# Two-layer forward pass with retention, linear recurrence, attention and MLPs

A Trainium2 kernel in raw Bass, and a series of changes to it. Each change is traced through the code, then its result is given.

The kernel multiplies the activations by 89 weight blocks of 512 columns, and `run_slots` walks them in slots: slot b runs the products of block b, save where `WOVEN_ORDER` trades two halves with a neighbouring slot, and the post-processing of block b − 1. The sync engine loads weight units into `raw`, the scalar engine copies halves into `w_hi`, the vector engine writes the remainders into `w_lo`, and both are rings of four halves. The tensor engine adds three products per k-tile and token tile into `acc[:, b % 2, tt, :]`. Finished blocks are evacuated, those in `TURNED` are transposed through `bank` or `turn`, and these become the next stationary operands or the inputs of the recurrence, retention and attention. Semaphores alone order the engines, and their expected counts come from tables such as `N_TURNED` and `N_SUMS`.

## The inputs

The reference program's inputs, by name, type and shape:

~~~text
x: float32 [1, 256, 2048]
norm_mix_w: float32 [2, 2048]
norm_mlp_w: float32 [2, 2048]
final_norm_w: float32 [2048]
hyb_w_in: float32 [1, 2048, 6144]
ret_norm_w: float32 [1, 1024]
lru_conv_w: float32 [1, 4, 1024]
lru_conv_b: float32 [1, 1024]
lru_w_a: float32 [1, 8, 128, 128]
lru_b_a: float32 [1, 1024]
lru_w_x: float32 [1, 8, 128, 128]
lru_b_x: float32 [1, 1024]
lru_lambda: float32 [1, 1024]
hyb_w_out: float32 [1, 2048, 2048]
attn_w_qkv: float32 [1, 2048, 2560]
attn_sinks: float32 [1, 32]
attn_w_out: float32 [1, 2048, 2048]
mlp_w_up: float32 [2, 2048, 8192]
mlp_w_down: float32 [2, 8192, 2048]
~~~

## The kernel

This version passes the check below. Parts that the changes do not touch are left out, as marked.

~~~python
from contextlib import ExitStack
import numpy as np
import concourse.bass as bass
from concourse import mybir
from concourse.alu_op_type import AluOpType as ALU
ACT = mybir.ActivationFunctionType
F32 = mybir.dt.float32
F32R = mybir.dt.float32r
AX_X = mybir.AxisListType.X
P = 128
QUAD = 32
QUADRANTS = P // QUAD
D_MODEL = 2048
SEQ = 256
TT = SEQ // P
KT = D_MODEL // P
NB = 512
COLS = D_MODEL // NB
FF = 4 * D_MODEL
CHUNKS = FF // D_MODEL
CHUNK = 64
EPS = 1e-6
RET_HEADS = 8
RET_DK = 128
HG = NB // RET_DK
LRU_BLOCKS = 8
LG = LRU_BLOCKS // 2
TAPS = 4
LRU_C = 8.0
GELU_2C = 2.0 * float(np.sqrt(2.0 / np.pi))
HD = 64
GROUP = 8
KV = 4
PAIRS = GROUP // 2
SCALE = HD ** -0.5
MASKED = -1e30
DECAY_W = SEQ + P
UNITS = 4
HALVES = 8
RING = 4
AHEAD = 4
MIX_IN = [("xb", 0), ("gate", 0), ("q", 0), ("k", 0), ("v", 0), ("g", 0),
          ("xb", 1), ("gate", 1), ("q", 1), ("k", 1), ("v", 1), ("g", 1)]
MIX_COL = {"q": 0, "k": 2, "v": 4, "g": 6, "xb": 8, "gate": 10}
RESIDUAL = [("res", j) for j in range(COLS)]
# ... lines 46 to 51 left out
BLOCKS = (MIX_IN + RESIDUAL + mlp_blocks("res")
          + [("kv", 0)] + [("aq", g) for g in range(KV)] + RESIDUAL + mlp_blocks("fin"))
NBLK = len(BLOCKS)
# ... lines 55 to 57 left out
ATT_OUT0 = QKV0 + 1 + KV
MLP1 = ATT_OUT0 + COLS
PERIOD = 2 * COLS
NORM_OF = [0] * MIX_OUT0 + [None] * COLS + [1] * 32 + [2] * (1 + KV) + [None] * COLS + [3] * 32
BY_ACT = {"xb", "gate", "q", "k", "v", "g", "kv", "aq", "up"}
TURNED = {"xb", "gate", "q", "k", "g", "kv", "aq", "up", "res"}
BY_QUADRANT = {"up", "res"}
SPLIT = {"g", "up", "res"}
PLAIN = TURNED - SPLIT
FROM_STAGE = {"xb", "gate", "kv", "aq"}
TURN_AT = {"aq": 0, "q": 4, "k": 4, "g": 4, "xb": 2, "gate": 2, "kv": 2}
QUADRANTS_AT = {"up": {1: 4, 2: 6, 3: 6}, "res": {1: 4, 2: 6, 3: 6}}
STATIONARY_STARTS = ({MIX_OUT0, MLP0, QKV0, ATT_OUT0, MLP1}
                     | {m + PERIOD * c + COLS for m in (MLP0, MLP1) for c in range(CHUNKS)})
WOVEN = ({MIX_OUT0, QKV0, ATT_OUT0}
         | {m + COLS * n for m in (MLP0, MLP1) for n in range(2 * CHUNKS)})
WOVEN_ORDER = ([(0, k) for k in range(6)] + [(1, 0), (1, 1), (0, 6), (0, 7)]
               + [(1, k) for k in range(2, 8)])
# ... lines 76 to 81 left out
def late(b):
    return 2 if b in WOVEN else 0
LRU_IN_SLOT = {2: 0, 3: 1, 4: 2, 5: 3, 8: 4, 9: 5, 10: 6, 11: 7}
LRU_BEFORE = {2: 4, 4: 6, 5: 8}
def lru_steps(b, k):
    return [(LRU_IN_SLOT[b - d], d * HALVES + k) for d in (1, 0) if b - d in LRU_IN_SLOT]
ATT_LATE = 1
def total(kinds, each):
    out = [0]
    for kind, _ in BLOCKS:
        out.append(out[-1] + (each if kind in kinds else 0))
    return out
INIT_HALVES = 2 * COLS
N_EVAC_ACT = total(BY_ACT, TT)
N_EVAC_DVE = total({"res", "down", "fin"}, TT)
N_TURNED = total(TURNED, 2)
N_SPLIT = total(SPLIT, 2)
def out_at(kind, b):
    return (max(QUADRANTS_AT[kind]) if kind in BY_QUADRANT else TURN_AT[kind]) + 1 + late(b)
N_SQUARED = total({"up"}, TT)
N_SUMS = total({"res", "fin"}, TT)
class Slot:
    def __init__(self, b, i=None):
        self.b, self.i = b, i
    def plus(self, start, per):
        return start if self.i is None else self.i * per + start
    def halves(self, n):
        return self.plus(self.b * HALVES + n, PERIOD * HALVES)
    def count(self, table, at, more=0):
        x = self.b + at
        per = table[x + PERIOD] - table[x] if self.i is not None else 0
        return self.plus(table[x] + more, per)
def run_slots(engine, body):
    def line(first, last):
        for b in range(first, last):
            body(Slot(b))
    line(0, MLP0 + 1)
    with engine.Fori(0, CHUNKS - 1) as i:
        for b in range(MLP0 + 1, MLP0 + 1 + PERIOD):
            body(Slot(b, i))
    line(MLP0 + 1 + PERIOD * (CHUNKS - 1), MLP1 + 1)
    with engine.Fori(0, CHUNKS - 1) as i:
        for b in range(MLP1 + 1, MLP1 + 1 + PERIOD):
            body(Slot(b, i))
    line(MLP1 + 1 + PERIOD * (CHUNKS - 1), NBLK + 1)
def row_groups(b):
    return [0, 2, 3, 1] if MIX_OUT0 <= b < MIX_OUT0 + COLS else [0, 1, 2, 3]
def rope_table():
    half = RET_DK // 2
    freqs = (np.float32(10000.0) ** (-np.arange(half, dtype=np.float32) / np.float32(half))).astype(np.float32)
    ang = np.arange(SEQ, dtype=np.float32)[:, None] * freqs[None, :]
    return np.concatenate([np.cos(ang), np.sin(ang)], axis=1).astype(np.float32)
# ... lines 134 to 139 left out
def build(nc, t):
    ctx = ExitStack()
    with ctx:
        def sb(name, shape, dt=F32):
            return ctx.enter_context(nc.sbuf_tensor(name, shape, dt))
        def sem(name):
            return ctx.enter_context(nc.semaphore(name))
# ... lines 147 to 166 left out
        AREA = 12300
# ... lines 168 to 214 left out
        acc = ctx.enter_context(nc.psum_tensor("acc", [P, 2, TT, NB], F32))
        bank = ctx.enter_context(nc.psum_tensor("bank", [P, 4, NB], F32))
# ... lines 217 to 275 left out
        probs_turned = sem("probs_turned")
        probs_t_ready = sem("probs_t_ready")
        att_done = sem("att_done")
        att_hi = sem("att_hi")
        att_lo = sem("att_lo")
        weighted = sem("weighted")
        y0_ready = sem("y0_ready")
        y1_ready = sem("y1_ready")
        stored = sem("stored")
        V_NORM = [0, KT, 2 * KT, 3 * KT]
        V_RET, V_CONV = 4 * KT, 4 * KT + 8
        V_CB, V_BA, V_BX, V_LAM = V_CONV + 32, V_CONV + 40, V_CONV + 48, V_CONV + 56
        def vec(c):
            return vecs[:, c:c + 1]
        def next_norm(b):
            return {MIX_OUT0: 1, MLP0: 2, ATT_OUT0: 3, MLP1: 4}[
                max(s for s in (MIX_OUT0, MLP0, ATT_OUT0, MLP1) if s <= b)]
# ... lines 293 to 296 left out
        def target(b):
            kind, j = BLOCKS[b]
            if kind == "up":
                return b_hi, b_lo, COLS * j, None
            if kind == "g":
                return b_hi, b_lo, HG * j, V_RET + HG * j
            return a_hi, a_lo, COLS * j, V_NORM[next_norm(b)] + COLS * j
        block = ctx.enter_context(nc.Block())
        @block.sync
        def _(sp):
            x_dram = t["x"].rearrange("a (t p) d -> p (a t) d", p=P)
            sp.dma_start(ident[:, :], t["ident"]).then_inc(ident_loaded, 16)
            def load_x(j):
                sp.dma_start(x[:, :, j * NB:(j + 1) * NB], x_dram[:, :, j * NB:(j + 1) * NB]).then_inc(x_loaded[j], 16)
            def load(slot, view):
                for q in range(UNITS):
                    b, k = piece(slot.b, 2 * q)
                    if slot.b == 0:
                        load_x(q)
                    else:
                        sp.wait_ge(lo_ready, slot.halves(2 * q + 2 - HALVES))
                    sp.dma_start(raw[:, q], view(row_groups(b)[k // 2], b - slot.b)).then_inc(raw_loaded[q], 16)
            def units(w):
                return w.rearrange("(g k p) (c n) -> c g p k n", p=P, k=KT // UNITS, n=NB)
            w_in = units(t["hyb_w_in"][0])
            for b, (kind, j) in enumerate(MIX_IN):
                load(Slot(b), lambda g, d: w_in[MIX_COL[kind] + j, g])
            w_out = units(t["hyb_w_out"][0])
            for j in range(COLS):
                load(Slot(MIX_OUT0 + j), lambda g, d: w_out[j + d, g])
            def load_mlp(layer, first):
                up = units(t["mlp_w_up"][layer])
                down = t["mlp_w_down"][layer].rearrange(
                    "(c g k p) (j n) -> c j g p k n", p=P, k=KT // UNITS, g=UNITS, n=NB)
                with sp.Fori(0, CHUNKS - 1) as c:
                    for j in range(COLS):
                        load(Slot(first + j, c), lambda g, d: up[c * COLS + j + d, g])
                    for j in range(COLS):
                        load(Slot(first + COLS + j, c), lambda g, d: down[c, j + d, g])
                c = CHUNKS - 1
                for j in range(COLS):
                    load(Slot(first + PERIOD * c + j), lambda g, d: up[c * COLS + j + d, g])
                for j in range(COLS):
                    load(Slot(first + PERIOD * c + COLS + j), lambda g, d: down[c, j + d, g])
            load_mlp(0, MLP0)
            w_qkv = units(t["attn_w_qkv"][0])
            qkv = [KV] + list(range(KV))
            for n in range(len(qkv)):
                load(Slot(QKV0 + n), lambda g, d: w_qkv[qkv[n + d], g])
            w_att = units(t["attn_w_out"][0])
            for j in range(COLS):
                load(Slot(ATT_OUT0 + j), lambda g, d: w_att[j + d, g])
            load_mlp(1, MLP1)
            y_dram = t["out"].rearrange("a (t p) d -> p (a t) d", p=P)
            for j in range(COLS):
                sp.wait_ge(y0_ready, j + 1)
                sp.wait_ge(y1_ready, j + 1)
                sp.dma_start(y_dram[:, :, j * NB:(j + 1) * NB], x[:, :, j * NB:(j + 1) * NB]).then_inc(stored, 16)
            sp.wait_ge(stored, 16 * COLS)
        @block.gpsimd
        def _(pool):
            nc.gpsimd.memset(xb_t[:, :, 0:TAPS - 1], 0.0).then_inc(zeroed, 1)
            rows = [("norm_mlp_w", 0, KT), ("norm_mix_w", 1, 2 * KT), ("norm_mlp_w", 1, 3 * KT)]
            for name, layer, r0 in rows:
                pool.dma_start(vec_rows[r0:r0 + KT, 0, :],
                               t[name][layer].rearrange("(k p) -> k p", p=P)).then_inc(vecs_loaded, 16)
            for name, r0, n in (("ret_norm_w", 0, 8), ("lru_conv_w", 8, 32), ("lru_conv_b", 40, 8),
                                ("lru_b_a", 48, 8), ("lru_b_x", 56, 8), ("lru_lambda", 64, 8)):
                src = t[name][0]
                src = src.rearrange("w (k p) -> (w k) p", p=P) if name == "lru_conv_w" else \
                    src.rearrange("(k p) -> k p", p=P)
                pool.dma_start(vec_rows[r0:r0 + n, 1, :], src).then_inc(vecs_loaded, 16)
            pool.dma_start(rope[:, :, :], t["rope"].rearrange("(t p) d -> p t d", p=P)).then_inc(rope_loaded, 16)
            def load_gate_w(half):
                for m, name in enumerate(("lru_w_a", "lru_w_x")):
                    pool.dma_start(gate_w[:, m], t[name][0, half * LG:(half + 1) * LG].rearrange(
                        "n c d -> c n d")).then_inc(gate_w_loaded, 16)
            def load_decay(half):
                pool.dma_start(decay[:, :, :], t["decay"][half * HG:(half + 1) * HG].rearrange(
                    "h p j -> p h j")).then_inc(decay_loaded, 16)
            pool.wait_ge(x_loaded[COLS - 1], 16)
            load_gate_w(0)
            load_decay(0)
            links = [0]
            def link(ins):
                links[0] += 1
                ins.then_inc(pool_chain, 1)
                pool.wait_ge(pool_chain, links[0])
            for n in range(LRU_BLOCKS):
                if n == LG:
                    pool.wait_ge(gates_done, LG)
                    load_gate_w(1)
                    pool.wait_ge(ret_decayed, HG)
                    load_decay(1)
                pool.wait_ge(turned_out, INIT_HALVES + N_TURNED[1 + 6 * (n // LG) + 1])
                if n > 0:
                    pool.wait_ge(lru_done, n)
                g = gate_t[:, n % LG, :]
                link(nc.gpsimd.tensor_tensor(gel[:, :], g, g, ALU.mult))
                link(nc.gpsimd.tensor_scalar(gel[:, :], gel[:, :], 0.044715, 1.0, ALU.mult, ALU.add))
                nc.gpsimd.tensor_tensor(gel2[:, :], gel[:, :], g, ALU.mult).then_inc(poly_done, 1)
                pool.wait_ge(gelsig_done, n + 1)
                nc.gpsimd.tensor_tensor(gel2[:, :], gel[:, :], g, ALU.mult).then_inc(gelu_done, 1)
            pool.wait_ge(turned_out, INIT_HALVES + N_TURNED[MIX_OUT0])
            pool.dma_start(sink.rearrange("p g h -> p (g h)"), t["attn_sinks"][0].partition_broadcast(P)
                           ).then_inc(late_loaded, 16)
            pool.dma_start(final_w[:, :], t["final_norm_w"].partition_broadcast(P)).then_inc(final_loaded, 16)
        @block.scalar
        def _(act):
            def cut_hi(slot, n):
                d, h = divmod(n, HALVES)
                if slot.b * HALVES + n >= NBLK * HALVES:
                    return
                if h % 2 == 0:
                    act.wait_ge(raw_loaded[h // 2], slot.plus(16 * (slot.b + d + 1), 16 * PERIOD))
                if slot.b * HALVES + n >= RING:
                    act.wait_ge(half_used, slot.halves(n - RING + 1))
                nc.scalar.activation(w_hi[:, h % RING], raw[:, h // 2, 2 * (h % 2):2 * (h % 2) + 2, :],
                                     ACT.Copy).then_inc(hi_ready, 1)
            def turned_parts(hi, kt, scale, n_turned, n_banks, by_quadrant=False):
                act.wait_ge(turned, n_turned)
                src = (turn if by_quadrant else bank)[:, n_banks, :].rearrange("p (k s) -> p k s", k=2)
                if scale is None:
                    nc.scalar.activation(hi[:, kt:kt + 2, :], src, ACT.Copy).then_inc(turned_hi, 1)
                else:
                    nc.scalar.activation(hi[:, kt, :], src[:, 0, :], ACT.Copy, scale=vec(scale))
                    nc.scalar.activation(hi[:, kt + 1, :], src[:, 1, :], ACT.Copy,
                                         scale=vec(scale + 1)).then_inc(turned_hi, 1)
            def square_sums(norm, j):
                for tt in range(TT):
                    if (norm, j, tt) != (0, 0, 0):
                        act.wait_ge(summed, TT * (COLS * norm + j) + tt)
                    nc.scalar.activation(junk[:, :], x[:, tt, j * NB:(j + 1) * NB], ACT.Square,
                                         accum_out=sums[:, norm, tt, j:j + 1]).then_inc(summed, 1)
            def root(norm):
                act.wait_ge(ms_ready, norm + 1)
                nc.scalar.activation(rms[:, norm, :], ms[:, norm, :], ACT.Sqrt).then_inc(rms_ready, 1)
            def leave(slot, kind, j):
                b = slot.b - 1
                act.wait_ge(half_used, slot.halves(late(b)))
                norm = NORM_OF[b]
                act.wait_ge(rinv_ready, norm + 1)
                for tt in range(TT):
                    src = acc[:, b % 2, tt, :]
                    s = rinv[:, norm, tt:tt + 1]
                    if kind == "g":
                        nc.scalar.activation(sig_g[:, tt, :], src, ACT.Sigmoid, scale=s).then_inc(sig_g_done, 1)
                    if kind == "v":
                        ins = nc.scalar.activation(v_tok[:, tt, :], src, ACT.Copy, scale=s)
                    elif kind == "kv":
                        nc.scalar.activation(v_att[:, tt, :], src[:, KV * HD:], ACT.Copy, scale=s)
                        ins = nc.scalar.activation(
                            stage[:, tt, :].rearrange("p (g two d) -> p g two d", g=KV, two=2),
                            src[:, 0:KV * HD].rearrange("p (g d) -> p g d", g=KV).unsqueeze(2)
                            .broadcast_to([P, KV, 2, HD]), ACT.Copy, scale=s)
                    else:
                        ins = nc.scalar.activation(stage[:, tt, :], src, ACT.Relu if kind == "up" else ACT.Copy, scale=s)
                    ins.then_inc(evac_act, 1)
                if kind == "up":
                    for tt in range(TT):
                        act.wait_ge(evac_act, slot.count(N_EVAC_ACT, -1, tt + 1))
                        nc.scalar.activation(stage[:, tt, :], stage[:, tt, :], ACT.Square).then_inc(squared, 1)
            def lru(n, step):
                if step == 5:
                    act.wait_ge(gates_done, n + 1)
                    act.wait_ge(soft_ready, 1)
                    for m, col in enumerate((V_BA, V_BX)):
                        nc.scalar.activation(ri[:, m, :], bank[:, 3, m * SEQ:(m + 1) * SEQ], ACT.Sigmoid,
                                             bias=vec(col + n)).then_inc(sig_done, 1)
                    act.wait_ge(poly_done, n + 1)
                    nc.scalar.activation(gel[:, :], gel2[:, :], ACT.Sigmoid, scale=GELU_2C).then_inc(gelsig_done, 1)
                if step == 6:
# ... lines 469 to 479 left out
            def retention(half, k):
# ... lines 481 to 484 left out
                if k == 6:
                    act.wait_ge(ret_ms_ready, half + 1)
                    nc.scalar.activation(ret_ms[:, :], ret_ms[:, :], ACT.Sqrt).then_inc(ret_rms_ready, 1)
            def attention(g, k):
                for tt in range(TT) if k == 3 else ():
                    n = TT * g + tt
                    act.wait_ge(max_done, n + 1)
                    for h in range(GROUP):
                        s = bank[:, 2 - 2 * tt + h // PAIRS, P * (h % PAIRS):P * (h % PAIRS) + P]
                        nc.scalar.activation(probs[:, tt, h, :], s, ACT.Exp, scale=SCALE,
                                             bias=neg_m[:, tt, h:h + 1], accum_out=den[:, tt, h:h + 1])
                    nc.scalar.activation(den_s[:, tt, :], den_s[:, tt, :], ACT.Exp).then_inc(exp_done, 1)
                for tt in range(TT) if k == 6 + ATT_LATE else ():
                    act.wait_ge(att_done, TT * g + tt + 1)
                    nc.scalar.activation(b_hi[:, PAIRS * g:PAIRS * (g + 1), tt * P:(tt + 1) * P],
                                         bank[:, 2 - 2 * tt, :].rearrange("p (q s) -> p q s", q=PAIRS),
                                         ACT.Copy).then_inc(att_hi, 1)
            def post(slot, k):
                b = slot.b - 1
                if b < 0:
                    return
                kind, j = BLOCKS[b]
                if k == late(b) and kind in BY_ACT:
                    leave(slot, kind, j)
                if k == 1 + late(b) and kind in ("res", "fin"):
                    act.wait_ge(evac_dve, slot.count(N_EVAC_DVE, 0))
                    square_sums(next_norm(b), j)
                if kind in SPLIT and k == out_at(kind, b):
                    hi, _, kt, scale = target(b)
                    for m in range(2):
                        turned_parts(hi, kt + 2 * m, None if scale is None else scale + 2 * m,
                                     slot.count(N_TURNED, -1, INIT_HALVES + m + 1), m, kind in BY_QUADRANT)
                if k == 4 and kind == "res" and j == COLS - 1:
                    root(next_norm(b))
            act.dma_start(vec_rows[0:KT, 0, :],
                          t["norm_mix_w"][0].rearrange("(k p) -> k p", p=P)).then_inc(norm0_loaded, 16)
            act.wait_ge(vecs_ready, 1)
            def x_parts(j):
                for m in range(2):
                    turned_parts(a_hi, COLS * j + 2 * m, COLS * j + 2 * m, 2 * j + m + 1, 2 * (j % 2) + m)
# ... lines 525 to 535 left out
            def body(slot):
                for k in range(HALVES):
                    post(slot, k)
                    b = slot.b
                    if slot.i is None and b == 0:
                        first_slot(k)
                    if slot.i is None and b == 1 and k == 4:
                        act.wait_ge(vecs_ready, 2)
                        act.wait_ge(soft_abs, 1)
                        nc.scalar.activation(soft[:, 1, :], soft[:, 0, :], ACT.Exp, scale=-1.0).then_inc(soft_exp, 1)
                    if slot.i is None and b - 1 >= 0 and b - 1 < NBLK:
                        kind, j = BLOCKS[b - 1]
                        for n, step in lru_steps(b, k):
                            lru(n, step)
                        if kind == "v":
                            retention(j, k)
                        if kind == "aq":
                            attention(j, k)
                    cut_hi(slot, AHEAD + k)
            run_slots(act, body)
            root(4)
            act.wait_ge(rinv_ready, 5)
            for j in range(COLS):
                act.wait_ge(weighted, TT * (j + 1))
                xs = x[:, 1, j * NB:(j + 1) * NB]
                nc.scalar.activation(xs, xs, ACT.Copy, scale=rinv[:, 4, 1:2]).then_inc(y1_ready, 1)
        @block.vector
        def _(dve):
            links = [0]
            def link(ins):
                links[0] += 1
                ins.then_inc(chain, 1)
                dve.wait_ge(chain, links[0])
            def cut_lo(slot, n):
                h = n % HALVES
                if slot.b * HALVES + n >= NBLK * HALVES:
                    return
                dve.wait_ge(hi_ready, slot.halves(n + 1))
                nc.vector.tensor_tensor(w_lo[:, h % RING], raw[:, h // 2, 2 * (h % 2):2 * (h % 2) + 2, :],
                                        w_hi[:, h % RING].bitcast(F32), ALU.subtract).then_inc(lo_ready, 1)
            def turned_parts(hi, lo, kt, scale, n_split, n_banks, by_quadrant=False):
                dve.wait_ge(turned_hi, n_split)
                src = (turn if by_quadrant else bank)[:, n_banks, :].rearrange("p (k s) -> p k s", k=2)
                if scale is None:
                    nc.vector.tensor_tensor(lo[:, kt:kt + 2, :], src, hi[:, kt:kt + 2, :].bitcast(F32),
                                            ALU.subtract).then_inc(turned_out, 1)
                else:
                    for e in range(2):
                        ins = nc.vector.scalar_tensor_tensor(
                            lo[:, kt + e, :], src[:, e, :], vec(scale + e), hi[:, kt + e, :].bitcast(F32),
                            ALU.mult, ALU.subtract)
                    ins.then_inc(turned_out, 1)
            def mean_square(norm, n_sums):
                dve.wait_ge(summed, n_sums)
                link(nc.vector.tensor_reduce(ms[:, norm, :], sums[:, norm, :, :], AX_X, ALU.add))
                nc.vector.tensor_scalar(ms[:, norm, :], ms[:, norm, :], 1.0 / D_MODEL, EPS,
                                        ALU.mult, ALU.add).then_inc(ms_ready, 1)
            def weigh(j):
                dve.wait_ge(final_loaded, 16)
                for tt in range(TT):
                    dve.wait_ge(summed, N_SUMS[NBLK - COLS + j] + TT * COLS + tt + 1)
                    xs = x[:, tt, j * NB:(j + 1) * NB]
                    nc.vector.tensor_tensor(xs, xs, final_w[:, j * NB:(j + 1) * NB], ALU.mult).then_inc(weighted, 1)
            def inverse(norm):
                dve.wait_ge(rms_ready, norm + 1)
                nc.vector.reciprocal(rinv[:, norm, :], rms[:, norm, :]).then_inc(rinv_ready, 1)
# ... lines 602 to 685 left out
            def attention(g, k):
                def scores(tt):
                    return bank[:, 2 - 2 * tt:4 - 2 * tt, :].rearrange("p e (q s) -> p (e q) s", q=PAIRS)
                if k == 0:
                    if g > 0:
                        dve.wait_ge(att_lo, TT * g)
                    nc.vector.memset(scores(0)[0:CHUNK, :, 0:CHUNK], MASKED).then_inc(masked, 1)
                if k in (2, 3):
                    tt = k - 2
                    n = TT * g + tt
                    dve.wait_ge(scores_done, n + 1)
                    dve.wait_ge(late_loaded, 16)
                    link(nc.vector.tensor_reduce(mx[:, tt, :], scores(tt), AX_X, ALU.max))
                    by_e = sink[:, g, :].rearrange("p (q e) -> p e q", e=2)
                    m = mx[:, tt, :].rearrange("p (e q) -> p e q", e=2)
                    link(nc.vector.scalar_tensor_tensor(m, m, SCALE, by_e, ALU.mult, ALU.max))
                    nc.vector.tensor_tensor(den_s[:, tt, :].rearrange("p (e q) -> p e q", e=2), by_e, m, ALU.subtract)
                    nc.vector.tensor_scalar(neg_m[:, tt, :], mx[:, tt, :], -1.0, None,
                                            ALU.mult).then_inc(max_done, 1)
                for tt in range(TT) if k == 3 else ():
                    n = TT * g + tt
                    dve.wait_ge(exp_done, n + 1)
                    link(nc.vector.tensor_tensor(den_i[:, tt, :], den[:, tt, :], den_s[:, tt, :], ALU.add))
                    link(nc.vector.reciprocal(den_i[:, tt, :], den_i[:, tt, :]))
                    nc.vector.tensor_tensor(probs[:, tt], probs[:, tt],
                                            den_i[:, tt, :].unsqueeze(2).broadcast_to([P, GROUP, P]),
                                            ALU.mult).then_inc(probs_ready, 1)
                for tt in range(TT) if k == 4 + ATT_LATE else ():
                    n = TT * g + tt
                    dve.wait_ge(probs_turned, n + 1)
                    nc.vector.tensor_copy(probs_t[:, tt], scores(tt)).then_inc(probs_t_ready, 1)
                for tt in range(TT) if k == 6 + ATT_LATE else ():
                    dve.wait_ge(att_hi, TT * g + tt + 1)
                    to = slice(PAIRS * g, PAIRS * (g + 1)), slice(tt * P, (tt + 1) * P)
                    nc.vector.tensor_tensor(b_lo[:, to[0], to[1]],
                                            bank[:, 2 - 2 * tt, :].rearrange("p (q s) -> p q s", q=PAIRS),
                                            b_hi[:, to[0], to[1]].bitcast(F32), ALU.subtract).then_inc(att_lo, 1)
            def turn_quadrants(slot, k, kind, j):
                at = {tick + late(slot.b - 1): n for tick, n in QUADRANTS_AT[kind].items()}
                if k not in at:
                    return
                if k == min(at):
                    dve.wait_ge(turned_out, slot.count(N_TURNED, -1, INIT_HALVES))
                if k == min(at) and kind == "up":
                    dve.wait_ge(squared, slot.count(N_SQUARED, 0))
                if k == min(at) and kind == "res":
                    dve.wait_ge(evac_dve, slot.count(N_EVAC_DVE, 0))
                src = stage if kind == "up" else x[:, :, j * NB:(j + 1) * NB]
                src = src.rearrange("p t (k f c) -> p t k f c", k=COLS, f=QUADRANTS)
                dst = turn.rearrange("p m (k t a c) -> p t (m k) a c", k=2, t=TT, a=QUADRANTS)
                done = sum(n for tick, n in at.items() if tick < k)
                for n in range(done, done + at[k]):
                    a, f = divmod(n, QUADRANTS)
                    ins = nc.vector.transpose(dst[f * QUAD:(f + 1) * QUAD, :, :, a, :],
                                              src[a * QUAD:(a + 1) * QUAD, :, :, f, :])
                if k == max(at):
                    ins.then_inc(turned, 2)
            def plain_target(kind, j):
                if kind == "xb":
                    return lambda m: xb_t[:, 2 * m:2 * m + 2, TAPS - 1:]
                tile = {"gate": gate_t, "q": q_t, "k": k_t, "kv": kk_t, "aq": qq_t}[kind]
                return lambda m: tile[:, 2 * m:2 * m + 2, :]
            def post(slot, k):
                b = slot.b - 1
                if b < 0:
                    return
                kind, j = BLOCKS[b]
                if k == late(b) and kind in ("res", "down", "fin"):
                    dve.wait_ge(half_used, slot.halves(late(b)))
                    for tt in range(TT):
                        xs = x[:, tt, j * NB:(j + 1) * NB]
                        nc.vector.tensor_tensor(xs, xs, acc[:, b % 2, tt, :], ALU.add).then_inc(evac_dve, 1)
                if k == 1 + late(b):
                    if kind in "qk":
                        dve.wait_ge(rope_loaded, 16)
                        dve.wait_ge(evac_act, slot.count(N_EVAC_ACT, 0))
                        rotate()
                    if kind == "g":
                        for tt in range(TT):
                            dve.wait_ge(evac_act, slot.count(N_EVAC_ACT, -1, tt + 1))
                            link(nc.vector.tensor_tensor(turn[:, tt, :], stage[:, tt, :], sig_g[:, tt, :], ALU.mult))
                            nc.vector.tensor_tensor(turn[:, tt, :], turn[:, tt, :], o_tok[:, tt, :],
                                                    ALU.mult).then_inc(gated, 1)
                    if kind == "kv":
                        dve.wait_ge(evac_act, slot.count(N_EVAC_ACT, 0))
                        nc.vector.memset(v_even[0:CHUNK, 0, :], 0.0)
                        nc.vector.tensor_copy(v_even[CHUNK:P, 0, :], v_att[0:CHUNK, 0, :])
# ... lines 773 to 776 left out
                if kind in TURNED and k == out_at(kind, b):
                    for m in range(2):
                        if kind in SPLIT:
                            hi, lo, kt, scale = target(b)
                            turned_parts(hi, lo, kt + 2 * m, None if scale is None else scale + 2 * m,
                                         slot.count(N_SPLIT, -1, INIT_HALVES + m + 1), m, kind in BY_QUADRANT)
                        elif kind in PLAIN:
                            dve.wait_ge(turned, slot.count(N_TURNED, -1, INIT_HALVES + m + 1))
                            nc.vector.tensor_copy(plain_target(kind, j)(m),
                                                  bank[:, m, :].rearrange("p (k s) -> p k s", k=2)
                                                  ).then_inc(turned_out, 1)
                if k == 3 + late(b) and kind == "fin" and j < COLS - 1:
                    weigh(j)
                if k == 3 and kind == "res" and j == COLS - 1:
# ... lines 791 to 811 left out
            def body(slot):
                for k in range(HALVES):
                    post(slot, k)
                    b = slot.b
                    if slot.i is None and b == 0:
                        first_slot(k)
                    if slot.i is None and b == 1 and k == 0:
                        inverse(0)
                    if slot.i is None and b == 1 and k == 4:
                        dve.wait_ge(zeroed, 1)
                        dve.wait_ge(vecs_ready, 2)
                        softplus()
                    if slot.i is None and b - 1 >= 0 and b - 1 < NBLK:
                        kind, j = BLOCKS[b - 1]
                        if kind == "v":
                            retention(j, k)
                        for n, step in lru_steps(b, k):
                            lru(n, step)
                        if kind == "aq":
                            attention(j, k)
                    cut_lo(slot, AHEAD + k)
            run_slots(dve, body)
            weigh(COLS - 1)
            mean_square(4, N_SUMS[NBLK] + TT * COLS)
            inverse(4)
            dve.wait_ge(rinv_ready, 5)
            for j in range(COLS):
                dve.wait_ge(weighted, TT * (j + 1))
                xs = x[:, 0, j * NB:(j + 1) * NB]
                nc.vector.tensor_scalar(xs, xs, rinv[:, 4, 0:1], None, ALU.mult).then_inc(y0_ready, 1)
        @block.tensor
        def _(pe):
            def products(slot, k):
                b, h = piece(slot.b, k)
                hi, lo = stationary(b)
                pe.wait_ge(lo_ready, slot.halves(k + 1))
                for e in range(2):
                    kt = 4 * row_groups(b)[h // 2] + 2 * (h % 2) + e
                    wh, wl = w_hi[:, k % RING, e, :], w_lo[:, k % RING, e, :]
                    first, last = h == 0 and e == 0, h == HALVES - 1 and e == 1
                    for tt in range(TT):
                        xh, xl = (s[:, kt, tt * P:(tt + 1) * P] for s in (hi, lo))
                        a = acc[:, b % 2, tt, :]
                        nc.tensor.matmul(a, xh, wh, start=first, stop=False)
                        nc.tensor.matmul(a, xh, wl, start=False, stop=False)
                        ins = nc.tensor.matmul(a, xl, wh, start=False, stop=last)
                ins.then_inc(half_used, 1)
            def turn_block(src, banks):
                for m in range(2):
                    for e in range(2):
                        for tt in range(TT):
                            c = (2 * m + e) * P
                            ins = nc.tensor.transpose(
                                bank[:, banks + m, e * SEQ + tt * P:e * SEQ + (tt + 1) * P],
                                src[:, tt, c:c + P], ident[:, :])
                    ins.then_inc(turned, 1)
            def post(slot):
                b = slot.b - 1
                kind, j = BLOCKS[b]
                if kind not in TURNED - BY_QUADRANT:
                    return
                if kind in FROM_STAGE:
                    pe.wait_ge(evac_act, slot.count(N_EVAC_ACT, 0))
                    src = stage
                elif kind in "qk":
                    pe.wait_ge(rotated, {("q", 0): 1, ("k", 0): 2, ("q", 1): 3, ("k", 1): 4}[(kind, j)])
                    src = turn
                else:
                    pe.wait_ge(gated, TT * (j + 1))
                    pe.wait_ge(ret_evac, TT * (j + 1))
                    src = turn
                if kind == "aq" and j > 0:
                    pe.wait_ge(att_lo, TT * j)
                pe.wait_ge(turned_out, slot.count(N_TURNED, -1, INIT_HALVES))
                turn_block(src, 0)
            def lru_gates(n):
# ... lines 888 to 940 left out
            def att_turn(g, tt):
                pe.wait_ge(probs_ready, TT * g + tt + 1)
                for h in range(GROUP):
                    ins = nc.tensor.transpose(
                        bank[:, 2 - 2 * tt + h // PAIRS, P * (h % PAIRS):P * (h % PAIRS) + P],
                        probs[:, tt, h, :], ident[:, :])
                ins.then_inc(probs_turned, 1)
            def att_value(g, tt):
                pe.wait_ge(values_ready, 1)
                pe.wait_ge(probs_t_ready, TT * g + tt + 1)
                o = bank[:, 2 - 2 * tt, :].rearrange("p (q s) -> p q s", q=PAIRS)
                for n in (2 * tt, 2 * tt + 1):
                    v = v_att[:, tt, :] if n % 2 else v_even[:, n // 2, :]
                    qs = slice((n % 2) * CHUNK, (n % 2 + 1) * CHUNK)
                    for e in range(2):
                        ins = nc.tensor.matmul(
                            o[e * HD:(e + 1) * HD, :, qs], v[:, g * HD:(g + 1) * HD],
                            probs_t[:, tt, PAIRS * e:PAIRS * (e + 1), qs], start=True, stop=True)
                ins.then_inc(att_done, 1)
            def attention(g, k):
                for what, tt in {1: [(att_scores, 0)], 2: [(att_scores, 1)],
                                 4 + ATT_LATE: [(att_turn, 0), (att_turn, 1)],
                                 5 + ATT_LATE: [(att_value, 0), (att_value, 1)]}.get(k, []):
                    what(g, tt)
            pe.wait_ge(ident_loaded, 16)
            pe.wait_ge(norm0_loaded, 16)
            nc.tensor.transpose(bank[:, 3, 0:KT], vec_rows[0:KT, 0, :], ident[0:KT, 0:KT]).then_inc(vecs_turned, 1)
            for j in range(2):
                pe.wait_ge(x_loaded[j], 16)
                if j == 1:
                    pe.wait_ge(vecs_ready, 1)
                turn_block(x[:, :, j * NB:(j + 1) * NB], 2 * j)
            def body(slot):
                b = slot.b
                if b == NBLK:
                    return
                if b >= 2:
                    if BLOCKS[b - 2][0] in BY_ACT:
                        pe.wait_ge(evac_act, slot.count(N_EVAC_ACT, -1))
                    else:
                        pe.wait_ge(evac_dve, slot.count(N_EVAC_DVE, -1))
                if b in STATIONARY_STARTS:
                    pe.wait_ge(turned_out, slot.count(N_TURNED, -1, INIT_HALVES))
                for k in range(HALVES):
                    if b == 0:
                        pe.wait_ge(turned_out, k + 1)
                    if b == MIX_OUT0 and k in LRU_BEFORE:
                        pe.wait_ge(lru_lo, LRU_BEFORE[k])
                    if b == ATT_OUT0 and k == 0:
                        pe.wait_ge(att_lo, TT * (KV - 1))
                    if b - 1 == ATT_OUT0 and k == 0:
                        pe.wait_ge(att_lo, TT * KV)
                    if b in WOVEN and k == HALVES - 2:
                        if BLOCKS[b - 1][0] in BY_ACT:
                            pe.wait_ge(evac_act, slot.count(N_EVAC_ACT, 0))
                        else:
                            pe.wait_ge(evac_dve, slot.count(N_EVAC_DVE, 0))
                    if b - 1 in STATIONARY_STARTS and k == 0:
                        pe.wait_ge(turned_out, slot.count(N_TURNED, -1, INIT_HALVES))
                    products(slot, k)
                    if b == 0 and k == 5:
                        pe.wait_ge(vecs_loaded, 144)
                        pe.wait_ge(turned_out, INIT_HALVES)
                        nc.tensor.transpose(bank[:, 2, 0:4 * KT], vec_rows[0:4 * KT, 0, :], ident[0:4 * KT, 0:4 * KT])
                        nc.tensor.transpose(bank[:, 2, 4 * KT:136], vec_rows[0:72, 1, :],
                                            ident[0:72, 0:72]).then_inc(vecs_turned, 1)
                    if b == 0 and k in (1, 3):
                        j = 2 + k // 2
                        pe.wait_ge(x_loaded[j], 16)
                        pe.wait_ge(turned_out, 2 * (j - 1))
                        turn_block(x[:, :, j * NB:(j + 1) * NB], 2 * (j % 2))
                    if b > 0:
                        kind, j = BLOCKS[b - 1]
                        if kind in TURN_AT and k == TURN_AT[kind] + late(b - 1):
                            post(slot)
                        if slot.i is None:
                            if kind == "v":
                                retention(j, k)
                            if b in LRU_IN_SLOT and k == 4:
                                lru_gates(LRU_IN_SLOT[b])
                            if kind == "aq":
                                attention(j, k)
            run_slots(pe, body)
_INS = ["x", "norm_mix_w", "norm_mlp_w", "final_norm_w", "hyb_w_in", "ret_norm_w", "lru_conv_w", "lru_conv_b",
        "lru_w_a", "lru_b_a", "lru_w_x", "lru_b_x", "lru_lambda", "hyb_w_out", "attn_w_qkv", "attn_sinks",
        "attn_w_out", "mlp_w_up", "mlp_w_down"]
def kernel(**inputs):
# ... lines 1028 to 1033 left out
    for name, a in given.items():
        arrays[f"in_{name}"] = a
        tensors[name] = nc.dram_tensor(f"in_{name}", a.shape, mybir.dt.from_np(a.dtype), kind="ExternalInput").ap()
    tensors["out"] = nc.dram_tensor("out_y", (1, SEQ, D_MODEL), F32, kind="ExternalOutput").ap()
# ... lines 1038 to 1041 left out
~~~

## The check

Each version is built for the chip and then run in the instruction-level simulator with its race detector on. The run must end, and the outputs must be finite and agree with the reference within bounds. A version can fail by a data race (a PSUM bank conflict among them), a semaphore race, a deadlock, NaN or inf, wrong values, a read of memory that it has not written, or a refusal by the build. The simulator fills memory that was never written with NaN and refuses most reads of bytes that still belong to an earlier tile.

## Change 1, to the kernel above

~~~diff
--- before.py
+++ after.py
@@ -323,29 +323,28 @@
                 load(Slot(b), lambda g, d: w_in[MIX_COL[kind] + j, g])
             w_out = units(t["hyb_w_out"][0])
             for j in range(COLS):
-                load(Slot(MIX_OUT0 + j), lambda g, d: w_out[j + d, g])
+                load(Slot(MIX_OUT0 + j), lambda g, d: w_out[j, g])
             def load_mlp(layer, first):
                 up = units(t["mlp_w_up"][layer])
                 down = t["mlp_w_down"][layer].rearrange(
                     "(c g k p) (j n) -> c j g p k n", p=P, k=KT // UNITS, g=UNITS, n=NB)
                 with sp.Fori(0, CHUNKS - 1) as c:
                     for j in range(COLS):
-                        load(Slot(first + j, c), lambda g, d: up[c * COLS + j + d, g])
+                        load(Slot(first + j, c), lambda g, d: up[c * COLS + j, g])
                     for j in range(COLS):
                         load(Slot(first + COLS + j, c), lambda g, d: down[c, j + d, g])
                 c = CHUNKS - 1
                 for j in range(COLS):
-                    load(Slot(first + PERIOD * c + j), lambda g, d: up[c * COLS + j + d, g])
+                    load(Slot(first + PERIOD * c + j), lambda g, d: up[c * COLS + j, g])
                 for j in range(COLS):
-                    load(Slot(first + PERIOD * c + COLS + j), lambda g, d: down[c, j + d, g])
+                    load(Slot(first + PERIOD * c + COLS + j), lambda g, d: down[c, j, g])
             load_mlp(0, MLP0)
             w_qkv = units(t["attn_w_qkv"][0])
-            qkv = [KV] + list(range(KV))
-            for n in range(len(qkv)):
-                load(Slot(QKV0 + n), lambda g, d: w_qkv[qkv[n + d], g])
+            for n, c in enumerate([KV] + list(range(KV))):
+                load(Slot(QKV0 + n), lambda g, d: w_qkv[c, g])
             w_att = units(t["attn_w_out"][0])
             for j in range(COLS):
-                load(Slot(ATT_OUT0 + j), lambda g, d: w_att[j + d, g])
+                load(Slot(ATT_OUT0 + j), lambda g, d: w_att[j, g])
             load_mlp(1, MLP1)
             y_dram = t["out"].rearrange("a (t p) d -> p (a t) d", p=P)
             for j in range(COLS):
@@ -724,8 +723,6 @@
                 at = {tick + late(slot.b - 1): n for tick, n in QUADRANTS_AT[kind].items()}
                 if k not in at:
                     return
-                if k == min(at):
-                    dve.wait_ge(turned_out, slot.count(N_TURNED, -1, INIT_HALVES))
                 if k == min(at) and kind == "up":
                     dve.wait_ge(squared, slot.count(N_SQUARED, 0))
                 if k == min(at) and kind == "res":
~~~

The change drops the offset `d` from every weight view in `load` calls that had it except the looped `down` view, and removes the `turned_out` wait in `turn_quadrants`. Two things are to be checked: whether the columns loaded into each unit of `raw` belong to the block that `piece` names, and whether every earlier read of `turn` is finished before the transposes overwrite it.

`load` takes `b, k = piece(slot.b, 2 * q)` and hands the view `b - slot.b`; `products` adds into `acc[:, b % 2, tt, :]` for the block that `piece` names. That distance is not always 0: `WOVEN_ORDER` lists `(1, 0), (1, 1)` before `(0, 6), (0, 7)`. A view without `d` fetches the slot's own column for the neighbour's piece. Those wrong values are compared only after the run has ended.

Block 16, the first `up`, has `late` 2 and is posted in slot 17: transposes into `turn` at k = 3 to 5, then two vector subtracts at k = 6 that read `turn` and raise `turned_out` to 37 and 38. Block 17 writes `turn` in slot 18, k = 1. The deleted wait asked for 8 + `N_TURNED[17]` = 38.

What remains is `squared`. The scalar engine squares after `half_used` 144, which rests on `lo_ready` 144, the `cut_lo` of slot 17, k = 3. Its own copies of `turn` rest on `turned`, block 16's last transpose. Both precede the subtracts, so no semaphore orders their reads of `turn` before the new write, and the vector queue's own order is not taken for one: a data race.

Verdict: it fails with a data race.

Result: the version failed with a data race.

~~~text
RaceCondition: Single-core race (core 0)
WRITE(turn) without proper synchronization with prior op READ(turn) which is DVE instruction #463, but this WRITE is only synchronized with DVE instructions through #461.
Prior Instruction I-4118 : DVE TensorTensor wait:S[turned_hi]>=R[DVE_tmp_4115] out=[dt.float32r@b_lo_set:[[4096, 128], [1, 512]]] in=[dt.float32@turn_set:[[1024, 128], [1, 512]], dt.float32@b_hi_set:[[4096, 128], [1, 512]]] op=AluOpType.subtract  update:S[turned_out]++1
Current Instruction I-4138 : DVE StreamTranspose wait:S[squared]>=R[DVE_tmp_4135] out=[dt.float32@turn_set:[[1024, 32], [128, 2], [256, 4], [1, 32]]] in=[dt.float32@stage_set:[[1024, 32], [128, 8], [1, 32]]] 
~~~

## Change 2, to the kernel above

~~~diff
--- before.py
+++ after.py
@@ -123,7 +123,7 @@
     with engine.Fori(0, CHUNKS - 1) as i:
         for b in range(MLP1 + 1, MLP1 + 1 + PERIOD):
             body(Slot(b, i))
-    line(MLP1 + 1 + PERIOD * (CHUNKS - 1), NBLK + 1)
+    line(MLP1 + 1 + PERIOD * (CHUNKS - 1), NBLK)
 def row_groups(b):
     return [0, 2, 3, 1] if MIX_OUT0 <= b < MIX_OUT0 + COLS else [0, 1, 2, 3]
 def rope_table():
@@ -279,8 +279,9 @@
         att_hi = sem("att_hi")
         att_lo = sem("att_lo")
         weighted = sem("weighted")
-        y0_ready = sem("y0_ready")
-        y1_ready = sem("y1_ready")
+        tile_done = sem("tile_done")
+        y_act = sem("y_act")
+        y_dve = sem("y_dve")
         stored = sem("stored")
         V_NORM = [0, KT, 2 * KT, 3 * KT]
         V_RET, V_CONV = 4 * KT, 4 * KT + 8
@@ -348,11 +349,14 @@
                 load(Slot(ATT_OUT0 + j), lambda g, d: w_att[j + d, g])
             load_mlp(1, MLP1)
             y_dram = t["out"].rearrange("a (t p) d -> p (a t) d", p=P)
-            for j in range(COLS):
-                sp.wait_ge(y0_ready, j + 1)
-                sp.wait_ge(y1_ready, j + 1)
-                sp.dma_start(y_dram[:, :, j * NB:(j + 1) * NB], x[:, :, j * NB:(j + 1) * NB]).then_inc(stored, 16)
-            sp.wait_ge(stored, 16 * COLS)
+            half = D_MODEL // 2
+            for tt in range(TT):
+                for m in range(2):
+                    sp.wait_ge(y_act, 2 * tt + m + 1)
+                    sp.wait_ge(y_dve, 2 * tt + m + 1)
+                    sp.dma_start(y_dram[:, tt, m * half:(m + 1) * half],
+                                 x[:, tt, m * half:(m + 1) * half]).then_inc(stored, 16)
+            sp.wait_ge(stored, 16 * 2 * TT)
         @block.gpsimd
         def _(pool):
             nc.gpsimd.memset(xb_t[:, :, 0:TAPS - 1], 0.0).then_inc(zeroed, 1)
@@ -553,12 +557,19 @@
                             attention(j, k)
                     cut_hi(slot, AHEAD + k)
             run_slots(act, body)
-            root(4)
-            act.wait_ge(rinv_ready, 5)
-            for j in range(COLS):
-                act.wait_ge(weighted, TT * (j + 1))
-                xs = x[:, 1, j * NB:(j + 1) * NB]
-                nc.scalar.activation(xs, xs, ACT.Copy, scale=rinv[:, 4, 1:2]).then_inc(y1_ready, 1)
+            last = slice((COLS - 1) * NB, COLS * NB)
+            for tt in range(TT):
+                act.wait_ge(evac_dve, N_EVAC_DVE[NBLK - 1] + tt + 1)
+                act.wait_ge(summed, N_SUMS[NBLK - 1] + TT * COLS + tt)
+                nc.scalar.activation(junk[:, :], x[:, tt, last], ACT.Square,
+                                     accum_out=sums[:, 4, tt, COLS - 1:COLS]).then_inc(summed, 1)
+                act.wait_ge(ms_ready, 5 + tt)
+                nc.scalar.activation(rms[:, 4, tt:tt + 1], ms[:, 4, tt:tt + 1], ACT.Sqrt).then_inc(rms_ready, 1)
+                act.wait_ge(rinv_ready, 5 + tt)
+                act.wait_ge(weighted, TT * (COLS - 1))
+                for j in (0, 2):
+                    xs = x[:, tt, j * NB:(j + 1) * NB]
+                    nc.scalar.activation(xs, xs, ACT.Copy, scale=rinv[:, 4, tt:tt + 1]).then_inc(y_act, 1)
         @block.vector
         def _(dve):
             links = [0]
@@ -831,14 +842,23 @@
                             attention(j, k)
                     cut_lo(slot, AHEAD + k)
             run_slots(dve, body)
-            weigh(COLS - 1)
-            mean_square(4, N_SUMS[NBLK] + TT * COLS)
-            inverse(4)
-            dve.wait_ge(rinv_ready, 5)
-            for j in range(COLS):
-                dve.wait_ge(weighted, TT * (j + 1))
-                xs = x[:, 0, j * NB:(j + 1) * NB]
-                nc.vector.tensor_scalar(xs, xs, rinv[:, 4, 0:1], None, ALU.mult).then_inc(y0_ready, 1)
+            last = slice((COLS - 1) * NB, COLS * NB)
+            for tt in range(TT):
+                r = rinv[:, 4, tt:tt + 1]
+                xs = x[:, tt, last]
+                dve.wait_ge(tile_done, tt + 1)
+                nc.vector.tensor_tensor(xs, xs, acc[:, (NBLK - 1) % 2, tt, :], ALU.add).then_inc(evac_dve, 1)
+                dve.wait_ge(summed, N_SUMS[NBLK - 1] + TT * COLS + tt + 1)
+                link(nc.vector.tensor_reduce(ms[:, 4, tt:tt + 1], sums[:, 4, tt, :], AX_X, ALU.add))
+                nc.vector.tensor_scalar(ms[:, 4, tt:tt + 1], ms[:, 4, tt:tt + 1], 1.0 / D_MODEL, EPS,
+                                        ALU.mult, ALU.add).then_inc(ms_ready, 1)
+                dve.wait_ge(rms_ready, 5 + tt)
+                nc.vector.reciprocal(r, rms[:, 4, tt:tt + 1]).then_inc(rinv_ready, 1)
+                dve.wait_ge(rinv_ready, 5 + tt)
+                dve.wait_ge(weighted, TT * (COLS - 1))
+                ys = x[:, tt, NB:2 * NB]
+                nc.vector.tensor_scalar(ys, ys, r, None, ALU.mult).then_inc(y_dve, 1)
+                nc.vector.scalar_tensor_tensor(xs, xs, r, final_w[:, last], ALU.mult, ALU.mult).then_inc(y_dve, 1)
         @block.tensor
         def _(pe):
             def products(slot, k):
@@ -856,6 +876,22 @@
                         nc.tensor.matmul(a, xh, wl, start=False, stop=False)
                         ins = nc.tensor.matmul(a, xl, wh, start=False, stop=last)
                 ins.then_inc(half_used, 1)
+            def last_products(slot):
+                b = slot.b
+                for tt in range(TT):
+                    for k in range(HALVES - RING, HALVES):
+                        if tt == 0:
+                            pe.wait_ge(lo_ready, slot.halves(k + 1))
+                        for e in range(2):
+                            kt = 4 * (k // 2) + 2 * (k % 2) + e
+                            xh, xl = (s[:, kt, tt * P:(tt + 1) * P] for s in (b_hi, b_lo))
+                            wh, wl = w_hi[:, k % RING, e, :], w_lo[:, k % RING, e, :]
+                            a = acc[:, b % 2, tt, :]
+                            last = k == HALVES - 1 and e == 1
+                            nc.tensor.matmul(a, xh, wh, start=False, stop=False)
+                            nc.tensor.matmul(a, xh, wl, start=False, stop=False)
+                            ins = nc.tensor.matmul(a, xl, wh, start=False, stop=last)
+                    ins.then_inc(tile_done, 1)
             def turn_block(src, banks):
                 for m in range(2):
                     for e in range(2):
@@ -997,7 +1033,10 @@
                             pe.wait_ge(evac_dve, slot.count(N_EVAC_DVE, 0))
                     if b - 1 in STATIONARY_STARTS and k == 0:
                         pe.wait_ge(turned_out, slot.count(N_TURNED, -1, INIT_HALVES))
-                    products(slot, k)
+                    if b < NBLK - 1 or k < HALVES - RING:
+                        products(slot, k)
+                    elif k == HALVES - RING:
+                        last_products(slot)
                     if b == 0 and k == 5:
                         pe.wait_ge(vecs_loaded, 144)
                         pe.wait_ge(turned_out, INIT_HALVES)
~~~

The change ends `run_slots` one slot earlier and finishes the last block one token tile at a time, through `last_products`, normalisation, scaling and stores. Two things are to be checked: whether `w_hi` and `w_lo` keep the last four halves until both tiles have used them, and whether each part of `x` is summed, weighted and scaled in order before its store.

`cut_hi` and `cut_lo` return for half 712 and above, so halves 4 to 7 of block 88 are the last to enter the four ring places. Their `cut_hi` calls wait for `half_used` up to 708, and `products` for k = 0 to 3 raises it to exactly 708. `last_products` waits for `lo_ready` 709 to 712 in its first tile; nothing overwrites the ring before the second. Each tile's `acc` is one 2 KiB bank, so adding tile 0 touches no bank that tile 1 is writing.

Per tile the vector engine waits for `tile_done`, adds and raises `evac_dve`. The scalar engine squares and raises `summed`; then `ms_ready`, `rms_ready` and `rinv_ready` step to `5 + tt`, each waited for. `weigh(0)` to `weigh(2)`, in slots 86 to 88, bring `weighted` to the 6 that both engines await; the last column is weighted and scaled in one instruction after its square. Columns 0 and 2 raise `y_act`, 1 and 3 `y_dve`. The store of half m waits for 2·tt + m + 1 on both, which covers its two columns, and four stores make the 64.

Verdict: it passes the check.

Result: the version passed the check.

## Change 3, to the kernel above

~~~diff
--- before.py
+++ after.py
@@ -61,12 +61,13 @@
 NORM_OF = [0] * MIX_OUT0 + [None] * COLS + [1] * 32 + [2] * (1 + KV) + [None] * COLS + [3] * 32
 BY_ACT = {"xb", "gate", "q", "k", "v", "g", "kv", "aq", "up"}
 TURNED = {"xb", "gate", "q", "k", "g", "kv", "aq", "up", "res"}
-BY_QUADRANT = {"up", "res"}
+DIRECT = {"xb", "gate", "kv"}
+BY_QUADRANT = {"up", "res"} | DIRECT
 SPLIT = {"g", "up", "res"}
-PLAIN = TURNED - SPLIT
-FROM_STAGE = {"xb", "gate", "kv", "aq"}
-TURN_AT = {"aq": 0, "q": 4, "k": 4, "g": 4, "xb": 2, "gate": 2, "kv": 2}
-QUADRANTS_AT = {"up": {1: 4, 2: 6, 3: 6}, "res": {1: 4, 2: 6, 3: 6}}
+PLAIN = TURNED - SPLIT - DIRECT
+FROM_STAGE = {"aq"}
+TURN_AT = {"aq": 0, "q": 4, "k": 4, "g": 4}
+QUADRANTS_AT = {kind: {1: 4, 2: 6, 3: 6} for kind in BY_QUADRANT}
 STATIONARY_STARTS = ({MIX_OUT0, MLP0, QKV0, ATT_OUT0, MLP1}
                      | {m + PERIOD * c + COLS for m in (MLP0, MLP1) for c in range(CHUNKS)})
 WOVEN = ({MIX_OUT0, QKV0, ATT_OUT0}
~~~

The change moves `xb`, `gate` and `kv` into `BY_QUADRANT` through a new set `DIRECT`, takes them out of `PLAIN`, `FROM_STAGE` and `TURN_AT`, gives them entries in `QUADRANTS_AT`, and edits only these tables. Two things are to be checked: whether `turn_quadrants` reads these kinds' data from `stage` and their values reach `xb_t`, `gate_t` and `kk_t`, and whether `turned_out` receives every increment that `N_TURNED` counts.

`turn_quadrants` picks `src = stage if kind == "up" else x[:, :, j * NB:(j + 1) * NB]`, and its `dst` is always `turn`. For `xb`, `gate` and `kv` it turns columns of `x`. These kinds have left `PLAIN`, so the `tensor_copy` through `plain_target` is not issued and none of their data reaches `xb_t`, `gate_t` or `kk_t`. Those tiles are left without their data, but the run stops first.

`N_TURNED` still counts 2 for every kind in `TURNED`. `turned_out` is raised only by `turned_parts` and by the `PLAIN` copies. The initial halves bring it to 8, and `xb` 0, posted in slot 1, adds nothing. In slot 2, k = 1, `gate` 0 makes the vector engine wait for 8 + `N_TURNED[1]` = 10.

The next block that would raise it is `q` 0, posted in slot 3 on that same vector queue, behind the wait. `cut_lo` has reached n = 4 of slot 2, so `lo_ready` stays at 21. The products of slot 2, k = 5, and the load of slot 3, q = 2, both need 22, and gpsimd waits for `turned_out` 12. The machine deadlocks.

Verdict: it deadlocks.

Result: the version deadlocked.

~~~text
DeadlockException: Deadlock detected!
simulate(): machine quiescent with 21 timeline(s) still parked — deadlock:
  core 0 I-1162: parked on SemWait { wait: SyncWait { sync_type: semaphore, id: 140, ant_name: Some("gates_done"), wait_mode: sem_ge_imm, wait_value: Some(1), wait_reg: None }, receive_overhead_ns: 4 }
  core 0 I-3402: parked on SemWait { wait: SyncWait { sync_type: semaphore, id: 126, ant_name: Some("turned_out"), wait_mode: sem_ge_imm, wait_value: Some(10), wait_reg: None }, receive_overhead_ns: 7 }
  core 0 I-3403: parked on DeviceAcquire { device: Engine { engine: DVE, component: WAIT_STAGE }, role: OTHER, parts: DeviceParts { mask: 65535, mode: 0 } }
  core 0 I-3404: parked on DeviceAcquire { device: Engine { engine: DVE, component: WAIT_STAGE }, role: OTHER, parts: DeviceParts { mask: 65535, mode: 0 } }
[cut]
~~~
